# A change to a kernel

A Trainium2 kernel in Tile. Each change is traced through the code before it is run; then its result is given, and at the end why.

## The inputs

From the reference program:

~~~python
D_MODEL = 1024
BATCH = 1
SEQ = 512
DEPTH = 1
CTX_LEN = 256
GRID_W = 64
N_MOD = 6
EPS = 1e-6
LRU_WIDTH = 1024
LRU_BLOCKS = 8
LRU_BLOCK = LRU_WIDTH // LRU_BLOCKS
CONV_WIDTH = 4
CONV_LEFT = 2
LRU_C = 8.0
HG_HEADS = 8
HG_DK = 128
HG_DV = 128
HG_QK_WIDTH = HG_HEADS * HG_DK
HG_V_WIDTH = HG_HEADS * HG_DV
HG_CHUNK = 64
N_EXPERTS = 32
TOP_K = 4
D_FF = 1024
SWIGLU_LIMIT = 7.0
SWIGLU_ALPHA = 1.702
MOE_BLOCK = 128
IN_SIZES = (LRU_WIDTH, LRU_WIDTH, HG_QK_WIDTH, HG_QK_WIDTH, HG_QK_WIDTH, HG_V_WIDTH, HG_V_WIDTH, D_MODEL, D_MODEL)
IN_COLS = sum(IN_SIZES)
kernel_name = "hybrid_rglru_hgrn2_moe_dit_block"
_first_inputs = setup_inputs
_narrow_inputs = setup_inputs
~~~

The reference program's inputs, by name, type and shape:

~~~text
x: float32 [1, 512, 1024]
c: float32 [1, 1024]
ctx: float32 [1, 256, 1024]
c_ctx: float32 [1024]
ada_w: float32 [1, 1024, 6144]
ada_b: float32 [1, 6144]
norm1_g: float32 [1, 1024]
norm2_g: float32 [1, 1024]
w_in: float32 [1, 1024, 9216]
lru_conv_w: float32 [1, 4, 1024]
lru_conv_b: float32 [1, 1024]
lru_wa: float32 [1, 2, 8, 128, 128]
lru_ba: float32 [1, 2, 8, 128]
lru_wx: float32 [1, 2, 8, 128, 128]
lru_bx: float32 [1, 2, 8, 128]
lru_lam: float32 [1, 2, 1024]
hg_lb_logits: float32 [2, 1024]
hg_norm_g: float32 [1, 128]
w_branch_a: float32 [1, 1024, 1024]
w_branch_b: float32 [1, 1024, 1024]
w_out: float32 [1, 1024, 1024]
router_w: float32 [1, 1024, 32]
router_b: float32 [1, 32]
moe_w1: float32 [1, 32, 1024, 2048]
moe_b1: float32 [1, 32, 2048]
moe_w2: float32 [1, 32, 1024, 1024]
moe_b2: float32 [1, 32, 1024]
final_g: float32 [1024]
~~~

## The kernel

This version passes the check below. Parts that the changes do not touch are left out, as marked.

~~~python
from contextlib import ExitStack
import concourse.bass as bass
import concourse.tile as tile
from concourse import mybir
from concourse.masks import make_identity
F32 = mybir.dt.float32
F32R = mybir.dt.float32r
BF16 = mybir.dt.bfloat16
F16 = mybir.dt.float16
I32 = mybir.dt.int32
U8 = mybir.dt.uint8
AF = mybir.ActivationFunctionType
OP = mybir.AluOpType
AX = mybir.AxisListType
PSUM = bass.MemoryType.PSUM
P = 128
D = 1024
KT = D // P
T = 512
TT = T // P
C = 256
CT = C // P
H = 8
E = 32
EPS = 1e-6
GELU_C = 0.7978845608028654
TRASH = 4 * T
XS = 1024.0
GS = 16384.0
WB = 13
UG = 4
AHEAD = 9
LU = 1
UI = 2
LD = 2
def body(ctx, tc, a, out, dbg):
    nc = tc.nc
    V, S, G, PE = nc.vector, nc.scalar, nc.gpsimd, nc.tensor
    def pool(stack, name, bufs=1, **kw):
        return stack.enter_context(tc.tile_pool(name=name, bufs=bufs, reuse_waits="tile", **kw))
    cst = pool(ctx, "cst")
    ident = cst.tile([P, P], F32, name="ident")
    make_identity(nc, ident)
    ones = cst.tile([P, P], F32, name="ones")
    V.memset(ones, 1.0)
    epsc = cst.tile([P, 1], F32, name="epsc")
    V.memset(epsc, EPS)
    vecT = cst.tile([P, P], F32, name="vecT")
    sT = cst.tile([P, KT, 2], F32, name="sT")
    mod01 = cst.tile([P, 2, KT, 2], F32, name="mod01")
    scA = cst.tile([P, KT, 2], F32, name="scA")
    ngh = cst.tile([P, 1], F32, name="ngh")
    lbT = cst.tile([P, H], F32, name="lbT")
    omT = cst.tile([P, H], F32, name="omT")
    c2T = cst.tile([P, H], F32, name="c2T")
    lp = cst.tile([P, 16], F32, name="lp")
    ln = cst.tile([P, 16], F32, name="ln")
    bah = cst.tile([P, 32], F32, name="bah")
    m3T = cst.tile([P, KT], F32, name="m3T")
    m4T = cst.tile([P, KT], F32, name="m4T")
    b1d = tc.dram_tile([96, 2 * D], BF16, name="b1d")
    def newton_rstd(st, r, var, n):
        q = st.tile([P, n], F32, name="nr_q", bufs=2)
        S.activation(q, var, AF.Sqrt)
        V.reciprocal(r, q)
        V.tensor_mul(q, r, r)
        V.tensor_mul(q, q, var)
        V.tensor_scalar(q, q, -0.5, 1.5, op0=OP.mult, op1=OP.add)
        V.tensor_mul(r, r, q)
    def split(dst, src, tmp):
        for i in range(len(dst)):
            S.copy(dst[i], src)
            if i < len(dst) - 1:
                V.tensor_sub(tmp, src, dst[i])
                src = tmp
    pre = ExitStack()
    yst = ExitStack()
    wp = pool(pre, "wp", side="right")
    psA = pool(pre, "psA", 4, space=PSUM)
    psB = pool(pre, "psB", 4, space=PSUM)
    def bank(p=None, name="aux"):
        return (p or psB).tile([P, 512], F32, name=name)
    ybp = pool(yst, "ybp")
    yb = [ybp.tile([P, T], F32, name="yb", bufs=KT) for _ in range(KT)]
    hst = ExitStack()
    hp = pool(hst, "hp", side="right")
    hT = [hp.tile([P, KT, T], F32R, name=f"hT{i}") for i in range(2)]
    hcst = ExitStack()
    hcp = pool(hcst, "hcp", side="right")
    hcT = [hcp.tile([P, KT, C], F32R, name=f"hcT{i}") for i in range(2)]
    def wpiece(src, shape=None, dst=None, bufs=4):
        raw = wp.tile([P, 512], F32, name="w_raw", bufs=4)
        nc.sync.dma_start(raw if shape is None else raw.rearrange("p (s c) -> p s c", s=shape), src)
        hi = (dst or wp).tile([P, 512], F32R, name="w_hi", bufs=bufs)
        lo = (dst or wp).tile([P, 512], F32R, name="w_lo", bufs=bufs)
        S.copy(hi, raw)
        V.tensor_sub(lo, raw, hi.bitcast(F32))
        return hi, lo
    def mm3(acc, l, r, first, last):
        for i, (x, y) in enumerate(((l[0], r[0]), (l[0], r[1]), (l[1], r[0]))):
            PE.matmul(acc, x, y, start=first and i == 0, stop=last and i == 2)
    w_in = a["w_in"][0].rearrange("r (s c) -> r s c", c=D)
    def projection(cols, act, n=4, ctx_cols=0, tform=False, shape=None, ps=psA):
        accs = [bank(ps, "acc" if ps is psA else "aux") for _ in range(n)]
        caccs = [bank() for _ in range(CT)] if ctx_cols else []
        def step(k):
            w = wpiece(cols(k), shape)
            f, l = k == 0, k == KT - 1
            for c in range(n):
                cs = slice(c * P, (c + 1) * P)
                if tform:
                    mm3(accs[c], [h[:, k, cs] for h in act], w, f, l)
                else:
                    mm3(accs[c], [x[:, cs] for x in w], [h[k] if type(h) is list else h[:, k, :] for h in act], f, l)
            for c in range(len(caccs)):
                mm3(caccs[c], [h[:, k, c * P:(c + 1) * P] for h in hcT], w, f, l)
        return accs, caccs, step
    def project(*args, **kw):
        accs, caccs, step = projection(*args, **kw)
        for k in range(KT):
            step(k)
        return accs, caccs
    def win(s, c0):
        return lambda k: w_in[k * P:(k + 1) * P, s, c0:c0 + 512]
    mrow = {}
    with ExitStack() as st:
        s1 = pool(st, "s1")
        vec0 = s1.tile([24, P], F32, name="vec0")
        vec = s1.tile([P, P], F32, name="vec")
# ... lines 130 to 142 left out
        abias = s1.tile([1, 2 * D], F32, name="abias")
        G.dma_start(abias, a["ada_b"][:, 0:2 * D])
        xt = [s1.tile([P, D], F32, name=f"xt{t}") for t in range(TT + CT)]
# ... lines 146 to 149 left out
        def ada(half):
            for k in range(KT):
                aw[half, k] = s1.tile([P, 2, 512], F32, name="aw", bufs=8)
                nc.sync.dma_start(aw[half, k], adv[k * P:(k + 1) * P, 0:2, half])
# ... lines 154 to 159 left out
        th = s1.tile([P, 16], F32, name="th16")
# ... lines 161 to 163 left out
        ssq = s1.tile([P, TT + CT], F32, name="ssq")
        rst = s1.tile([P, TT + CT], F32, name="rst")
        junk = s1.tile([P, D], F32, name="junk")
        xT = s1.tile([P, KT, T], F32, name="xT")
        cT = s1.tile([P, KT, C], F32, name="cT")
        def tokens(lo, hi):
            for t in range(lo, hi):
                S.activation(junk, xt[t], AF.Square, accum_out=ssq[:, t:t + 1])
# ... lines 172 to 183 left out
        def modulation(half):
# ... lines 185 to 194 left out
            mr = s1.tile([P, 256], F32, name="mr", bufs=2)
# ... lines 196 to 208 left out
        def modulate(half, s):
            src, dst = ((xT, hT), (cT, hcT))[s]
            for k in range(half * 4, half * 4 + 4):
                A_, B_ = scA[:, k, s:s + 1], mod01[:, 0, k, s:s + 1]
                S.activation(dst[0][:, k, :], src[:, k, :], AF.Identity, scale=A_, bias=B_)
                V.tensor_scalar(src[:, k, :], src[:, k, :], A_, B_, op0=OP.mult, op1=OP.add)
                V.tensor_sub(dst[1][:, k, :], src[:, k, :], dst[0][:, k, :].bitcast(F32))
# ... lines 216 to 232 left out
        e2 = s1.tile([P, 2, H], F32, name="e2")
        lg = vecT[:, 112:128].rearrange("p (l g) -> p l g", l=2)
        mx = s1.tile([P, H], F32, name="mx")
# ... lines 236 to 243 left out
        z = s1.tile([P, 16], F32, name="z16")
        ss = s1.tile([P, 16], F32, name="ss16")
        lam = vecT[:, 64:80]
        S.activation(z, lam, AF.Abs)
        S.activation(z, z, AF.Exp, scale=-1.0 / 64)
        for _ in range(6):
# ... lines 250 to 260 left out
        V.scalar_tensor_tensor(lp, lp, 2.0, z, op0=OP.mult, op1=OP.add)
# ... lines 262 to 269 left out
    with ExitStack() as st:
        hg = pool(st, "hg")
        v = hg.tile([P, TT, D], F32, name="v")
        vc = hg.tile([P, CT, D], F32, name="vc")
        bm = [hg.tile([P, T], F32, name=f"bm{d}") for d in range(2)]
        tri = [hg.tile([P, P], U8, name=f"tri{d}") for d in range(2)]
        trn = [hg.tile([P, P], F32, name=f"trn{d}") for d in range(2)]
        sb = [[hg.tile([P, T], F32, name=f"sb{d}{i}") for i in range(2)] for d in range(2)]
        lbb = hg.tile([P, D], F32, name="lbb")
        c2b = hg.tile([P, D], F32, name="c2b")
        l3s = ExitStack()
        l3 = pool(l3s, "l3")
        with ExitStack() as s2:
            lt = pool(s2, "lt")
            for d in range(2):
                V.memset(bm[d], 1.0)
                V.memset(bm[d].rearrange("p (b c) -> p b c", c=P)[:, :, (0, P - 1)[d]:(0, P - 1)[d] + 1], 0.0)
                tf = lt.tile([P, P], F32, name="tf")
# ... lines 288 to 294 left out
        abt = [l3.tile([P, 512], F32, name=f"abt{i}") for i in range(2)]
# ... lines 296 to 298 left out
        b1q = l3.tile([96, 2 * D], BF16, name="b1q")
        for c0 in range(0, 2 * D, 512):
            cs = slice(c0, c0 + 512)
            b1t = l3.tile([E, 512], F32, name="b1t")
            b1u = l3.tile([E, 512], F32, name="b1u")
# ... lines 304 to 306 left out
        n2 = l3.tile([KT, P], F32, name="n2")
        S.dma_start(n2, a["norm2_g"][0].rearrange("(k p) -> k p", p=P))
        def modulation(n):
# ... lines 310 to 312 left out
            w = l3.tile([P, 2 * D], F32, name="aw2", bufs=2)
# ... lines 314 to 317 left out
            if k == KT - 1:
                mrow[i] = cst.tile([P, 512], F32, name=f"mrow{i}")
# ... lines 320 to 322 left out
        vproj.append(projection(win(5, 512), hT, ctx_cols=512, tform=True))
# ... lines 324 to 335 left out
        for src, dst in ((lbT, lbb), (c2T, c2b)):
            for half in range(2):
                pt = bank()
                for c in range(4):
                    dg = l3.tile([P, P], F32, name="dg", bufs=2)
# ... lines 341 to 343 left out
        for i, dst in ((0, m3T), (1, m4T)):
# ... lines 345 to 350 left out
        pt = bank()
# ... lines 352 to 357 left out
        def head(p, hh, u, k, q2, sg, S0):
# ... lines 359 to 362 left out
            for d in range(2):
# ... lines 364 to 366 left out
                gb = hw.tile([P, T], F32, name="gb")
# ... lines 368 to 372 left out
                Bt = hw.tile([P, T], F32, name="Bt")
                At = hw.tile([P, T], F32, name="At")
                Ot = hw.tile([P, TT, 2, 64], F32, name="Ot")
                Kt = hw.tile([P, T], F32, name="Kt")
                Gt = hw.tile([P, T], F32, name="Gt")
                eg = hw.tile([P, TT], F32, name="eg")
# ... lines 379 to 422 left out
                kt = hw.tile([P, 3 * P], F32, name="kt")
# ... lines 424 to 428 left out
                for i, b in enumerate(order):
# ... lines 430 to 433 left out
                    if i < 3:
                        sn = hw.tile([P, P], F32, name="sn", bufs=4)
                        V.scalar_tensor_tensor(sn, st_, eg[:, b:b + 1], up[:, i * P:(i + 1) * P], op0=OP.mult, op1=OP.add)
                        st_ = sn
            sq = hw.tile([P, T], F32, name="sq")
# ... lines 439 to 445 left out
            if "o" in dbg:
                od = hw.tile([P, T], F32, name="od")
                V.tensor_copy(od, o)
                nc.sync.dma_start(dbg["o"][:, h, :], od)
        for p in range(H // 2):
            accs, caccs = project(lambda k: w_in[k * P:(k + 1) * P, 3:5, p * 256:p * 256 + 256], hT, ctx_cols=512, shape=2)
            u = hg.tile([P, 4, T], F32, name="u")
            kk = hg.tile([P, 4, T], F32, name="kk")
# ... lines 454 to 461 left out
            uc = hg.tile([P, CT, 512], F32, name="uc")
            kc = hg.tile([P, CT, 512], F32, name="kc")
# ... lines 464 to 489 left out
            S0 = hg.tile([P, 4, P], F32, name="S0")
# ... lines 491 to 494 left out
            q2 = hg.tile([P, 2, T], F32, name="q2")
            sg = hg.tile([P, 2, T], F32, name="sg")
# ... lines 497 to 505 left out
    def halves(y, own, name, p):
        hi, lo = [], []
        for k in range(KT):
            hi.append((own if k else p).tile([P, T], F32R, name=name if k else "yhi", **({"bufs": KT} if k else {})))
            lo.append(p.tile([P, T], F32R, name="ylo", bufs=KT))
            S.copy(hi[k], y[k])
            V.tensor_sub(lo[k], y[k], hi[k].bitcast(F32))
        return hi, lo
    yap = pool(yst, "yap")
    ya = [yap.tile([P, T], F32, name="ya", bufs=KT) for _ in range(KT)]
    mp = pool(yst, "mp")
    thm = [mp.tile([P, KT, T], F32, name=f"thm{i}") for i in range(2)]
    with ExitStack() as st:
        rg = pool(st, "rg")
        W = C + T
# ... lines 521 to 523 left out
        for half in range(2):
            accs, caccs = project(win(0, half * 512), hT, ctx_cols=512)
            axc = axp.tile([P, CT, 512], F32, name="axc")
            for t in range(CT):
                (S.copy if t % 2 else V.tensor_copy)(axc[:, t, :], caccs[t])
            for c in range(4):
# ... lines 530 to 533 left out
                u = rg.tile([P, W], F32, name="ru", bufs=8)
# ... lines 535 to 546 left out
        def lru(g):
            u = us[g]
            wg = rg.tile([P, 2, 2, P], F32, name="wg", bufs=2)
            for i, n in enumerate(("lru_wa", "lru_wx")):
                nc.sync.dma_start(wg[:, i], a[n][0, :, g].rearrange("d i j -> i d j"))
            rt = rg.tile([P, 2, W], F32, name="rt")
            it = rg.tile([P, 2, W], F32, name="it")
            mt = rg.tile([P, 2, W], F32, name="mt")
            for d in range(2):
# ... lines 556 to 568 left out
                a2 = rg.tile([P, W], F32, name="a2")
# ... lines 570 to 572 left out
            hs = rg.tile([P, 2, W], F32, name="hs")
# ... lines 574 to 583 left out
        def merge_gate(i, half):
            accs, _ = project(win(7 + i, half * 512), hT)
            for c in range(4):
                S.activation(thm[i][:, half * 4 + c, :], accs[c], AF.Tanh, scale=0.5)
        def branch_gate(half):
            accs, _ = project(win(1, half * 512), hT)
            for c in range(4):
                g = half * 4 + c
                x = accs[c]
                t1 = rg.tile([P, T], F32, name="ge1", bufs=2)
                S.activation(t1, x, AF.Square)
                V.tensor_scalar(t1, t1, GELU_C * 0.044715, GELU_C, op0=OP.mult, op1=OP.add)
                V.tensor_mul(t1, t1, x)
                S.activation(t1, t1, AF.Tanh)
                V.scalar_tensor_tensor(t1, t1, 1.0, x, op0=OP.add, op1=OP.mult)
                V.scalar_tensor_tensor(ya[g], t1, 0.5, ya[g], op0=OP.mult, op1=OP.mult)
        def branch(i, half, y, ps=psA):
            w, th = (("w_branch_a", thm[0]), ("w_branch_b", thm[1]))[i]
            accs, _ = project(lambda k: a[w][0, k * P:(k + 1) * P, half * 512:half * 512 + 512], y, ps=ps)
            for c in range(4):
                j = half * 4 + c
                V.scalar_tensor_tensor(th[:, j, :], th[:, j, :], 1.0, accs[c], op0=OP.add, op1=OP.mult)
        for g in range(8):
            lru(g)
# ... lines 608 to 613 left out
        branch_gate(1)
        branch(1, 1, yz, psB)
        if "ya" in dbg:
            for k in range(KT):
                nc.sync.dma_start(dbg["ya"][:, k], ya[k])
    hst.close()
    op_ = pool(pre, "op", side="right")
    wo = pool(pre, "wo", side="right")
    mg = [op_.tile([P, KT, T], F32R, name=f"mg{i}") for i in range(2)]
    with ExitStack() as st:
        bp = pool(st, "bp")
        yz = halves(ya, yap, "ya", bp)
        for half in range(2):
            branch(0, half, yz)
            for j in range(half * 4, half * 4 + 4):
                V.tensor_add(thm[0][:, j, :], thm[0][:, j, :], thm[1][:, j, :])
                S.copy(mg[0][:, j, :], thm[0][:, j, :])
                V.tensor_sub(mg[1][:, j, :], thm[0][:, j, :], mg[0][:, j, :].bitcast(F32))
    if "mg" in dbg:
        nc.sync.dma_start(dbg["mg"], thm[0])
    yst.close()
    mo = pool(ctx, "mo")
    base = mo.tile([P, TT, D], F32, name="base")
    hp2 = [mo.tile([P, TT, D], F16, name=f"hp{i}") for i in range(2)]
    m5b = mo.tile([P, D], F32, name="row", bufs=1)
    v8 = mo.tile([P, TT, 8], F32, name="v8")
    o4 = mo.tile([P, TT, 4, E], F32, name="o4")
    m5g = mo.tile([P, 256], F32, name="m5g")
    L = mo.tile([P, TT, E], F32, name="L")
    Gd = mo.tile([P, TT, E], F32, name="Gd")
    info = mo.tile([P, TT, E, 5], F16, name="info")
    pos = mo.tile([P, TT, E], F32, name="pos")
    cnt = mo.tile([1, E + 1], I32, name="cnt")
    more = mo.tile([1, E], I32, name="more")
    gT = mo.tile([P, P], F32, name="gT")
    b2 = mo.tile([P, D], F32, name="b2")
    b1p = mo.tile([96, 2 * D], BF16, name="b1p")
    sel = mo.tile([96, E], BF16, name="sel")
    acc = tc.dram_tile([TRASH + P, 256], F32, name="acc")
    av = acc[0:TRASH, :].rearrange("(t p g) c -> t p (g c)", p=P, g=4)
    V.memset(sel, 0.0)
    for i in range(3):
        G.affine_select(out=sel[32 * i:32 * i + 32, :], in_=ones[32 * i:32 * i + 32, :E], pattern=[[-1, E]], base=0,
                        channel_multiplier=1, compare_op=OP.is_equal, fill=0.0)
    with ExitStack() as st:
        wk = pool(st, "wk", 2)
        zt = wk.tile([P, 256], F32, name="zt", bufs=1)
        V.memset(zt, 0.0)
        G.dma_start(acc[TRASH:, :], zt)
        m2b = wk.tile([P, D], F32, name="m2b", bufs=1)
        for hf in range(2):
            hs_ = slice(hf * 512, (hf + 1) * 512)
            G.partition_broadcast(m2b[:, hs_], mrow[0][32 * hf:32 * hf + 1, :], channels=P)
            G.partition_broadcast(m5b[:, hs_], mrow[1][64 + 32 * hf:65 + 32 * hf, :], channels=P)
        V.tensor_scalar_mul(m2b, m2b, 0.5)
        for g in range(4):
            V.tensor_scalar_mul(m5g[32 * g:32 * g + 32, :], m5b[32 * g:32 * g + 32, 256 * g:256 * g + 256], 0.5 / GS)
        io32 = wk.tile([P, E], F32, name="io32", bufs=1)
        G.iota(io32, [[1, E]], base=0, channel_multiplier=0, allow_small_or_imprecise_dtypes=True)
        onesb = wk.tile([P, P], BF16, name="onesb", bufs=1)
        V.memset(onesb, 1.0)
        before = wk.tile([P, P], BF16, name="before", bufs=1)
        G.affine_select(out=before, in_=onesb, pattern=[[1, P]], base=0, channel_multiplier=-1,
                        compare_op=OP.is_gt, fill=0.0)
        wos = [[wpiece(a["w_out"][0, k * P:(k + 1) * P, hf * 512:(hf + 1) * 512],
                       **({} if k < 2 else {"dst": wo, "bufs": 2 * KT - 4})) for hf in range(2)] for k in range(KT)]
        for t in range(TT):
            nc.sync.dma_start(base[:, t, :], a["x"][0, t * P:(t + 1) * P, :])
        rw = wk.tile([P, KT, E], F32, name="rw", bufs=1)
        S.dma_start(rw, a["router_w"][0].rearrange("(k p) e -> p k e", p=P))
        rb = wk.tile([P, E], F32, name="rb", bufs=1)
        S.dma_start(rb, a["router_b"].to_broadcast([P, E]))
# ... lines 686 to 688 left out
        i8 = wk.tile([P, TT, 8], mybir.dt.uint32, name="i8", bufs=1)
        fi = wk.tile([P, TT, 4], F32, name="fi", bufs=1)
        mk = wk.tile([P, TT, E], F32, name="mk", bufs=1)
        mkb = wk.tile([P, TT, E], BF16, name="mkb", bufs=1)
        def wout(po, t, hf, ks):
            for k in ks:
                mm3(po, [m[:, k, t * P:(t + 1) * P] for m in mg], wos[k][hf], k == 0, k == KT - 1)
        pos_ = {}
        for t in range(TT):
            if t % 2 == 0:
                for u in (t, t + 1):
                    for hf in range(2):
                        pos_[u, hf] = bank(psA, "acc")
                        if t == 0:
                            wout(pos_[u, hf], u, hf, range(4))
            if t == 0:
                pt = bank()
                for k in range(KT):
                    PE.matmul(pt[:, :E], m3T[:, k:k + 1].to_broadcast([P, P]), rw[:, k, :], start=k == 0, stop=k == KT - 1)
                V.tensor_add(rb, rb, pt[:, :E])
                V.tensor_mul(rw, rw, m4T[:, :, None].to_broadcast([P, KT, E]))
                V.tensor_scalar_mul(m4T, m4T, 1.0 / XS)
            for hf in range(2):
                wout(pos_[t, hf], t, hf, range(4 if t < 2 else 0, KT))
                hs_ = slice(hf * 512, (hf + 1) * 512)
                tmp = wk.tile([P, 512], F32, name="otmp")
                V.tensor_mul(tmp, pos_[t, hf], m2b[:, hs_])
                V.tensor_add(base[:, t, hs_], base[:, t, hs_], tmp)
            h2T = wk.tile([P, KT, P], F32, name="h2T", bufs=2)
            var = wk.tile([P, 2], F32, name="var")
            for hf in range(2):
                hs_ = slice(hf * 512, (hf + 1) * 512)
                pt = bank()
                for k in range(4):
                    PE.transpose(pt[:, k * P:(k + 1) * P], base[:, t, hf * 512 + k * P:hf * 512 + (k + 1) * P], ident)
                (S.copy if hf else V.tensor_copy)(h2T[:, hf * 4:hf * 4 + 4, :].rearrange("p k t -> p (k t)"), pt)
                sq = wk.tile([P, 512], F32, name="sq", bufs=1)
                S.activation(sq, base[:, t, hs_], AF.Square, accum_out=var[:, hf:hf + 1])
            V.tensor_add(var[:, 0:1], var[:, 0:1], var[:, 1:2])
            V.tensor_scalar(var[:, 0:1], var[:, 0:1], 1.0 / D, EPS, op0=OP.mult, op1=OP.add)
            r = wk.tile([P, 1], F32, name="rs")
            newton_rstd(wk, r, var[:, 0:1], 1)
            if "x1" in dbg:
                nc.sync.dma_start(dbg["x1"][t * P:(t + 1) * P, :], base[:, t, :])
            pl = bank()
            for k in range(KT):
                PE.matmul(pl[:, :E], h2T[:, k, :], rw[:, k, :], start=k == 0, stop=k == KT - 1)
            V.scalar_tensor_tensor(L[:, t, :], pl[:, :E], r, rb, op0=OP.mult, op1=OP.add)
            V.max(v8[:, t, :], L[:, t, :])
            V.max_index(i8[:, t, :], v8[:, t, :], L[:, t, :])
            V.tensor_copy(fi[:, t, :], i8[:, t, 0:4])
            V.tensor_tensor(o4[:, t], io32[:, None, :].to_broadcast([P, 4, E]), fi[:, t, :, None].to_broadcast([P, 4, E]),
                            op=OP.is_equal)
            V.tensor_reduce(mk[:, t, :], o4[:, t].rearrange("p k e -> p e k"), axis=AX.X, op=OP.add)
            V.tensor_copy(mkb[:, t, :], mk[:, t, :])
            pp = bank()
            for t2 in range(t + 1):
                PE.matmul(pp[:, :E], before if t2 == t else onesb, mkb[:, t2, :], start=t2 == 0, stop=t2 == t)
            V.scalar_tensor_tensor(pos[:, t, :], pp[:, :E], 1.0, mk[:, t, :], op0=OP.add, op1=OP.mult)
            V.tensor_scalar_add(pos[:, t, :], pos[:, t, :], -1.0)
            xh = wk.tile([P, D], F32, name="xh")
            V.tensor_scalar_mul(r, r, XS)
            S.mul(xh, base[:, t, :], r)
            split([h[:, t, :] for h in hp2], xh, wk.tile([P, D], F32, name="hr", bufs=1))
        if "logits" in dbg:
            nc.sync.dma_start(dbg["logits"].rearrange("(a p) e -> p a e", p=P), L)
        pn = bank()
        for t in range(TT):
            PE.matmul(pn[:, :E], onesb, mkb[:, t, :], start=t == 0, stop=t == TT - 1)
        V.tensor_copy(cnt[:, :E], pn[0:1, :E])
        V.tensor_reduce(cnt[:, E:E + 1], pn[0:1, :E], axis=AX.X, op=OP.max)
        mf = wk.tile([1, 2, E], F32, name="mf", bufs=1)
        V.tensor_scalar(mf[:, 0], pn[0:1, :E], 64.0, None, op0=OP.is_gt)
        for b in range(3, 5):
            V.tensor_scalar(mf[:, 1], pn[0:1, :E], 32.0 * b, None, op0=OP.is_gt)
            V.tensor_add(mf[:, 0], mf[:, 0], mf[:, 1])
        V.tensor_copy(more, mf[:, 0])
    pre.close()
    with ExitStack() as st:
        ew = pool(st, "ew", side="right")
        ek = pool(st, "ek", 2)
        ps = pool(st, "ps", 2, space=PSUM)
        B = 32
        NB = 5
        iota = ek.tile([P, P * NB], F16, name="iota", bufs=1)
        G.iota(iota, [[B, NB], [0, 4], [1, B]], base=0, channel_multiplier=0, allow_small_or_imprecise_dtypes=True)
        pid4 = ek.tile([P, 1], F32, name="pid4", bufs=1)
        G.iota(pid4, [[0, 1]], base=0, channel_multiplier=4, allow_small_or_imprecise_dtypes=True)
        tr0 = ek.tile([P, 1], F32, name="tr0", bufs=1)
        gp = ek.tile([P, 1], F32, name="gp", bufs=1)
        G.iota(tr0, [[0, 1]], base=TRASH, channel_multiplier=1, allow_small_or_imprecise_dtypes=True)
        for g in range(4):
            V.memset(gp[B * g:B * g + B, :], float(g))
        V.tensor_sub(gp, gp, tr0)
        GR = [slice(B * g, B * g + B) for g in range(4)]
        def gates():
            ex = ek.tile([P, TT, 4], F32, name="ex", bufs=1)
            V.tensor_sub(ex, v8[:, :, 0:4], v8[:, :, 0:1].to_broadcast([P, TT, 4]))
            S.activation(ex, ex, AF.Exp)
            og = ek.tile([P, TT, 4, E], F32, name="og", bufs=1)
            den = ek.tile([P, TT, 1], F32, name="den", bufs=1)
            V.tensor_reduce(den, ex, axis=AX.X, op=OP.add)
            V.reciprocal(den, den)
            V.tensor_mul(ex, ex, den.to_broadcast([P, TT, 4]))
            for t in range(TT):
                V.tensor_mul(og[:, t], o4[:, t], ex[:, t, :, None].to_broadcast([P, 4, E]))
            V.tensor_reduce(Gd, og.rearrange("p t k e -> p t e k"), axis=AX.X, op=OP.add)
            for t in range(TT):
                V.tensor_scalar_add(info[:, t, :, 0], pid4.to_broadcast([P, E]), 4.0 * P * t)
            V.memset(info[:, :, :, 1:2], 1.0)
            gr = ek.tile([P, TT, E], F32, name="gr", bufs=1)
            V.tensor_scalar_mul(o4[:, :, 0], Gd, GS)
            split([info[:, :, :, 2 + i] for i in range(3)], o4[:, :, 0], gr)
            pt = ps.tile([P, 512], F32, name="aux")
            PE.transpose(pt[:, :P], Gd.rearrange("p t e -> p (t e)"), ident)
            V.tensor_copy(gT, pt[:, :P])
        def rows(nb):
            hts = [ek.tile([P, KT, B * min(2, nb - b)], F32, name=f"ht{b}", bufs=1 if b else 2) for b in range(0, nb, 2)]
            ats = [ek.tile([P, 256], F32, name=f"at{b}", bufs=1) for b in range(nb)]
            return hts, ats, ek.tile([P, nb], I32, name=f"idx{nb}", bufs=3), ek.tile([P, nb], F32, name=f"gv{nb}", bufs=3)
        def part(hts, b):
            return hts[b // 2][:, :, B * (b % 2):B * (b % 2) + B]
        def pick(nb, sel_pos):
            oh = ek.tile([P, TT, nb * P], F16, name=f"oh{nb}", bufs=1)
            for t in range(TT):
                V.tensor_scalar(oh[:, t], iota[:, :nb * P], sel_pos(t), None, op0=OP.is_equal)
            return oh
        def gather(oh, b, ht):
            n = ht.shape[-1]
            slots = oh.rearrange("p t (b g s) -> p t b g s", g=4, s=B)[:, :, b:b + n // B, 0]
            pg = ps.tile([P, KT, n], F32, name="aux")
            for k in range(KT):
                for t in range(TT):
                    for i in range(2):
                        PE.matmul(pg[:, k, :], hp2[i][:, t, k * P:(k + 1) * P], slots[:, t],
                                  start=t == 0 and i == 0, stop=t == TT - 1 and i == 1)
            V.tensor_mul(ht, pg, m4T[:, :, None].to_broadcast([P, KT, n]))
            V.tensor_add(ht, ht, m3T[:, :, None].to_broadcast([P, KT, n]))
        def place(e, oh, b0, nb, idx, gv):
            pi = ps.tile([P, nb, 5], F32, name="pi", bufs=1)
            for b in range(nb):
                for t in range(TT):
                    PE.matmul(pi[:, b, :], oh[:, t, P * (b0 + b):P * (b0 + b) + P], info[:, t, e, :],
                              start=t == 0, stop=t == TT - 1)
            tt = ek.tile([P, nb], F32, name=f"tt{nb}")
            V.tensor_scalar(tt, pi[:, :, 1], gp, tr0, op0=OP.mult, op1=OP.add)
            V.tensor_add(idx[:, b0:b0 + nb], tt, pi[:, :, 0])
            V.tensor_reduce(gv[:, b0:b0 + nb], pi[:, :, 2:5], axis=AX.X, op=OP.add)
        def w1(e, k):
            w = ew.tile([P, 2 * D], F32, name="w", bufs=WB)
            nc.sync.dma_start(w, a["moe_w1"][0, e, k * P:(k + 1) * P, :])
            return w
        def w2(e, k):
            w = ew.tile([P, 2, D], F32, name="w", bufs=WB)
            for i in range(2):
                nc.sync.dma_start(w[:, i, :], a["moe_w2"][0, e, (2 * k + i) * P:(2 * k + i + 1) * P, :])
            return w
        def up(e, k, w, ht, q):
            of = lambda x, g: x.rearrange("p (i g c) -> p g i c", g=4, c=64)[:, g]
            for g in range(4):
                if k == 0:
                    PE.matmul(q[GR[g], :], sel[:, e:e + 1].to_broadcast([96, B]), of(b1p, g), start=True, stop=False,
                              tile_position=(0, B * g))
                PE.matmul(q[GR[g], :], ht[:, k, :], of(w, g), start=False, stop=k == KT - 1, tile_position=(0, B * g))
        def swiglu(q, at):
            qv = q.rearrange("p (j two) -> p j two", two=2)
            hg, th, hu = (ek.tile([P, 256], F32, name=n) for n in ("hg", "th", "hu"))
            V.tensor_scalar_min(hg, qv[:, :, 0], 7.0)
            S.activation(th, hg, AF.Tanh, scale=0.851)
            V.tensor_scalar(hu, qv[:, :, 1], 7.0, -7.0, op0=OP.min, op1=OP.max)
            V.scalar_tensor_tensor(hu, hu, 1.0, hg, op0=OP.add, op1=OP.mult)
            V.scalar_tensor_tensor(hu, th, 1.0, hu, op0=OP.add, op1=OP.mult)
            V.transpose(at, hu)
        def down(k, w, at, y):
            for g in range(4):
                PE.matmul(y[GR[g], :], at[:, k * B:(k + 1) * B], w[:, g * 256:(g + 1) * 256],
                          start=k == 0, stop=k == KT - 1, tile_position=(0, B * g))
        def put(y, idx, gv):
            yo = ek.tile([P, 256], F32, name="yo", bufs=8)
            V.scalar_tensor_tensor(yo, y, gv, m5g, op0=OP.mult, op1=OP.mult)
            G.indirect_dma_start(out=acc, out_offset=bass.IndirectOffsetOnAxis(ap=idx, axis=0),
                                 in_=yo, in_offset=None, compute_op=OP.add)
        parts = [(f, e, k) for e in range(E) for f, n in ((w1, KT), (w2, KT // 2)) for k in range(n)]
        held = []
        def weights(n):
            need = min(n + AHEAD - len(held), len(parts))
            for _ in range(max(0, need)):
                f, e, k = parts[0]
                del parts[0]
                held.append(f(e, k))
            ws = held[:n]
            del held[:n]
            return ws
        weights(0)
        cv = nc.values_load_multi_w_load_instructions(more[0:1, 0:E], min_val=0, max_val=NB - 2)[1]
        ET = mybir.EngineType
        def more_of(e, *engines):
            return tc.Switch({x: cv[e] for x in engines}, NB - 1)
        def bias():
            for hf in range(2):
                hs_ = slice(hf * 512, (hf + 1) * 512)
                for t in range(TT):
                    ts_ = slice(E * t, E * t + E)
                    pb = ps.tile([P, 512], F32, name="aux")
                    PE.matmul(pb, gT[ts_, :], b2[ts_, hs_], start=True, stop=True, tile_position=(E * t, 0))
                    tmp = ek.tile([P, 512], F32, name="btmp")
                    V.tensor_mul(tmp, pb, m5b[:, hs_])
                    V.tensor_add(base[:, t, hs_], base[:, t, hs_], tmp)
            for t in range(TT):
                G.dma_start(av[t], base[:, t, :])
            S.dma_start(fg, a["final_g"][None, :].to_broadcast([P, D]))
        fg = mo.tile([P, D], F32, name="row", bufs=1)
        def both(steps, f, lead):
            for i in range(len(steps) + lead):
                if i < len(steps):
                    f(steps[i], 0)
                if i >= lead:
                    f(steps[i - lead], 1)
        def ready(e, first=None):
            tiles = rows(NB)
            oh = pick(NB, lambda t: pos[:, t, e:e + 1])
            gather(oh, 0, tiles[0][0])
            if first:
                first()
            place(e, oh, 0, 2, *tiles[2:])
            return tiles, oh
        with tc.manual_schedule(engines={ET.PE}):
            nxt = ready(0, gates)
            for e in range(E):
                (hts, ats, idx, gv), oh = nxt
                qs = [ps.tile([P, 512], F32, name="q") for _ in range(2)]
                qs += [ps.tile([P, 512], F32, name="r", bufs=3) for _ in range(NB - 2)]
# ... lines 921 to 949 left out
                ys = [ps.tile([P, 256], F32, name="q") for b in range(2)]
                ys += [ps.tile([P, 256], F32, name="r", bufs=3) for _ in range(NB - 2)]
# ... lines 952 to 963 left out
        LAST = B * NB
        with tc.If(nc.values_load(cnt[0:1, E:E + 1], min_val=0, max_val=T) > LAST):
            for e in range(E):
                ce = nc.values_load(cnt[0:1, e:e + 1], min_val=0, max_val=T)
                with tc.If(ce > LAST):
                    left = ek.tile([P, TT], F32, name="left", bufs=1)
                    V.tensor_scalar_add(left, pos[:, :, e], -float(LAST))
                    with tc.For_i(0, (ce - (LAST - 2 * B + 1)) // (2 * B), 1):
# ... lines 972 to 976 left out
                        qs = [ps.tile([P, 512], F32, name="q") for _ in range(2)]
# ... lines 978 to 983 left out
                        ys = [ps.tile([P, 256], F32, name="q") for _ in range(2)]
# ... lines 985 to 991 left out
    with ExitStack() as st:
# ... lines 993 to 995 left out
        for t in range(TT):
            y = base[:, t, :]
            sq = fp.tile([P, D], F32, name="fsq")
            var = fp.tile([P, 1], F32, name="fvar")
            r = fp.tile([P, 1], F32, name="fr")
# ... lines 1001 to 1005 left out
INS = ["x", "c", "ctx", "c_ctx", "ada_w", "ada_b", "norm1_g", "norm2_g", "w_in", "lru_conv_w", "lru_conv_b",
       "lru_wa", "lru_ba", "lru_wx", "lru_bx", "lru_lam", "hg_lb_logits", "hg_norm_g", "w_branch_a", "w_branch_b",
       "w_out", "router_w", "router_b", "moe_w1", "moe_b1", "moe_w2", "moe_b2", "final_g"]
def kernel(**inputs):
# ... lines 1010 to 1014 left out
    for name in INS:
        x = np.ascontiguousarray(inputs[name])
        arrays[f"in_{name}_dram"] = x
        args[name] = nc.dram_tensor(f"in_{name}_dram", x.shape, mybir.dt.from_np(x.dtype), kind="ExternalInput").ap()
    out = nc.dram_tensor("out_0_dram", (1, T, D), F32, kind="ExternalOutput").ap()
# ... lines 1020 to 1024 left out
~~~

## The check

Each version is built for the chip and then run in the instruction-level simulator with its race detector on. The run must end, and the outputs must be finite and agree with the reference within bounds. A version can fail by a data race, a semaphore race, a deadlock, NaN or inf, wrong values, a read of memory that it has not written, or a refusal by the build. The simulator fills memory that was never written with NaN and refuses most reads of bytes that still belong to an earlier tile. Tile gives a tile its slot at its first write; tiles of one tag take their slots in the order in which the code first writes them, while other ready work may be reordered; a deadlock over slots is found when the kernel is built.

## Change 1, to the kernel above

~~~diff
--- before.py
+++ after.py
@@ -27,9 +27,11 @@
 TRASH = 4 * T
 XS = 1024.0
 GS = 16384.0
-WB = 13
+WA = 6
+WL = 7
 UG = 4
 AHEAD = 9
+KS = 6
 LU = 1
 UI = 2
 LD = 2
@@ -88,11 +90,13 @@
     hcst = ExitStack()
     hcp = pool(hcst, "hcp", side="right")
     hcT = [hcp.tile([P, KT, C], F32R, name=f"hcT{i}") for i in range(2)]
-    def wpiece(src, shape=None, dst=None, bufs=4):
+    def wpiece(src, shape=None, scale=None):
         raw = wp.tile([P, 512], F32, name="w_raw", bufs=4)
         nc.sync.dma_start(raw if shape is None else raw.rearrange("p (s c) -> p s c", s=shape), src)
-        hi = (dst or wp).tile([P, 512], F32R, name="w_hi", bufs=bufs)
-        lo = (dst or wp).tile([P, 512], F32R, name="w_lo", bufs=bufs)
+        if scale is not None:
+            G.tensor_mul(raw, raw, scale)
+        hi = wp.tile([P, 512], F32R, name="w_hi", bufs=4)
+        lo = wp.tile([P, 512], F32R, name="w_lo", bufs=4)
         S.copy(hi, raw)
         V.tensor_sub(lo, raw, hi.bitcast(F32))
         return hi, lo
@@ -618,8 +622,15 @@
                 nc.sync.dma_start(dbg["ya"][:, k], ya[k])
     hst.close()
     op_ = pool(pre, "op", side="right")
-    wo = pool(pre, "wo", side="right")
     mg = [op_.tile([P, KT, T], F32R, name=f"mg{i}") for i in range(2)]
+    m2b = op_.tile([P, D], F32, name="m2b")
+    rw = op_.tile([P, KT, E], F32, name="rw")
+    rb = op_.tile([P, E], F32, name="rb")
+    for hf in range(2):
+        G.partition_broadcast(m2b[:, hf * 512:(hf + 1) * 512], mrow[0][32 * hf:32 * hf + 1, :], channels=P)
+    G.tensor_scalar_mul(m2b, m2b, 0.5)
+    S.dma_start(rw, a["router_w"][0].rearrange("(k p) e -> p k e", p=P))
+    S.dma_start(rb, a["router_b"].to_broadcast([P, E]))
     with ExitStack() as st:
         bp = pool(st, "bp")
         yz = halves(ya, yap, "ya", bp)
@@ -629,8 +640,12 @@
                 V.tensor_add(thm[0][:, j, :], thm[0][:, j, :], thm[1][:, j, :])
                 S.copy(mg[0][:, j, :], thm[0][:, j, :])
                 V.tensor_sub(mg[1][:, j, :], thm[0][:, j, :], mg[0][:, j, :].bitcast(F32))
-    if "mg" in dbg:
-        nc.sync.dma_start(dbg["mg"], thm[0])
+        pt = bank()
+        for k in range(KT):
+            PE.matmul(pt[:, :E], m3T[:, k:k + 1].to_broadcast([P, P]), rw[:, k, :], start=k == 0, stop=k == KT - 1)
+        V.tensor_add(rb, rb, pt[:, :E])
+        V.tensor_mul(rw, rw, m4T[:, :, None].to_broadcast([P, KT, E]))
+        V.tensor_scalar_mul(m4T, m4T, 1.0 / XS)
     yst.close()
     mo = pool(ctx, "mo")
     base = mo.tile([P, TT, D], F32, name="base")
@@ -655,17 +670,43 @@
     for i in range(3):
         G.affine_select(out=sel[32 * i:32 * i + 32, :], in_=ones[32 * i:32 * i + 32, :E], pattern=[[-1, E]], base=0,
                         channel_multiplier=1, compare_op=OP.is_equal, fill=0.0)
-    with ExitStack() as st:
-        wk = pool(st, "wk", 2)
-        zt = wk.tile([P, 256], F32, name="zt", bufs=1)
+    moe = ExitStack()
+    ek = pool(moe, "ek", 2)
+    early = pool(moe, "early")
+    places = [(early, f"w{i}") for i in range(WA)]
+    turn = [0]
+    def place_w(shape):
+        p, n = places[turn[0] % len(places)]
+        turn[0] += 1
+        return p.tile(shape, F32, name=n, tag=n)
+    def w1(e, k):
+        w = place_w([P, 2 * D])
+        nc.sync.dma_start(w, a["moe_w1"][0, e, k * P:(k + 1) * P, :])
+        return w
+    def w2(e, k):
+        w = place_w([P, 2, D])
+        for i in range(2):
+            nc.sync.dma_start(w[:, i, :], a["moe_w2"][0, e, (2 * k + i) * P:(2 * k + i + 1) * P, :])
+        return w
+    parts = [(f, e, k) for e in range(E) for f, n in ((w1, KT), (w2, KT // 2)) for k in range(n)]
+    held = []
+    def load(n):
+        for _ in range(min(n, len(parts))):
+            f, e, k = parts[0]
+            del parts[0]
+            held.append(f(e, k))
+    def weights(n):
+        load(n + AHEAD - len(held))
+        ws = held[:n]
+        del held[:n]
+        return ws
+    if True:
+        wk = ek
+        zt = wk.tile([P, 256], F32, name="zt", tag="at1", bufs=1)
         V.memset(zt, 0.0)
         G.dma_start(acc[TRASH:, :], zt)
-        m2b = wk.tile([P, D], F32, name="m2b", bufs=1)
         for hf in range(2):
-            hs_ = slice(hf * 512, (hf + 1) * 512)
-            G.partition_broadcast(m2b[:, hs_], mrow[0][32 * hf:32 * hf + 1, :], channels=P)
-            G.partition_broadcast(m5b[:, hs_], mrow[1][64 + 32 * hf:65 + 32 * hf, :], channels=P)
-        V.tensor_scalar_mul(m2b, m2b, 0.5)
+            G.partition_broadcast(m5b[:, hf * 512:(hf + 1) * 512], mrow[1][64 + 32 * hf:65 + 32 * hf, :], channels=P)
         for g in range(4):
             V.tensor_scalar_mul(m5g[32 * g:32 * g + 32, :], m5b[32 * g:32 * g + 32, 256 * g:256 * g + 256], 0.5 / GS)
         io32 = wk.tile([P, E], F32, name="io32", bufs=1)
@@ -675,14 +716,8 @@
         before = wk.tile([P, P], BF16, name="before", bufs=1)
         G.affine_select(out=before, in_=onesb, pattern=[[1, P]], base=0, channel_multiplier=-1,
                         compare_op=OP.is_gt, fill=0.0)
-        wos = [[wpiece(a["w_out"][0, k * P:(k + 1) * P, hf * 512:(hf + 1) * 512],
-                       **({} if k < 2 else {"dst": wo, "bufs": 2 * KT - 4})) for hf in range(2)] for k in range(KT)]
         for t in range(TT):
-            nc.sync.dma_start(base[:, t, :], a["x"][0, t * P:(t + 1) * P, :])
-        rw = wk.tile([P, KT, E], F32, name="rw", bufs=1)
-        S.dma_start(rw, a["router_w"][0].rearrange("(k p) e -> p k e", p=P))
-        rb = wk.tile([P, E], F32, name="rb", bufs=1)
-        S.dma_start(rb, a["router_b"].to_broadcast([P, E]))
+            S.dma_start(base[:, t, :], a["x"][0, t * P:(t + 1) * P, :])
         S.dma_start(b1p, b1d)
         for t in range(TT):
             S.dma_start(b2[E * t:E * t + E, :], a["moe_b2"][0])
@@ -690,49 +725,49 @@
         fi = wk.tile([P, TT, 4], F32, name="fi", bufs=1)
         mk = wk.tile([P, TT, E], F32, name="mk", bufs=1)
         mkb = wk.tile([P, TT, E], BF16, name="mkb", bufs=1)
-        def wout(po, t, hf, ks):
-            for k in ks:
-                mm3(po, [m[:, k, t * P:(t + 1) * P] for m in mg], wos[k][hf], k == 0, k == KT - 1)
-        pos_ = {}
-        for t in range(TT):
-            if t % 2 == 0:
-                for u in (t, t + 1):
-                    for hf in range(2):
-                        pos_[u, hf] = bank(psA, "acc")
-                        if t == 0:
-                            wout(pos_[u, hf], u, hf, range(4))
-            if t == 0:
-                pt = bank()
-                for k in range(KT):
-                    PE.matmul(pt[:, :E], m3T[:, k:k + 1].to_broadcast([P, P]), rw[:, k, :], start=k == 0, stop=k == KT - 1)
-                V.tensor_add(rb, rb, pt[:, :E])
-                V.tensor_mul(rw, rw, m4T[:, :, None].to_broadcast([P, KT, E]))
-                V.tensor_scalar_mul(m4T, m4T, 1.0 / XS)
+        pw = [[bank(*((psA, "acc") if t < 2 else (psB, "aux"))) for hf in range(2)] for t in range(TT)]
+        wos = {}
+        def wout(t, hf, k):
+            mm3(pw[t][hf], [m[:, k, t * P:(t + 1) * P] for m in mg], wos[k, hf], k == 0, k == KT - 1)
+        for k in range(KT):
             for hf in range(2):
-                wout(pos_[t, hf], t, hf, range(4 if t < 2 else 0, KT))
                 hs_ = slice(hf * 512, (hf + 1) * 512)
-                tmp = wk.tile([P, 512], F32, name="otmp")
-                V.tensor_mul(tmp, pos_[t, hf], m2b[:, hs_])
-                V.tensor_add(base[:, t, hs_], base[:, t, hs_], tmp)
-            h2T = wk.tile([P, KT, P], F32, name="h2T", bufs=2)
+                wos[k, hf] = wpiece(a["w_out"][0, k * P:(k + 1) * P, hs_], scale=m2b[:, hs_])
+                if (2 * k + hf) % 2 == 1 and len(held) < WA:
+                    load(1)
+                if k < KS:
+                    for t in range(TT):
+                        wout(t, hf, k)
+        def rest(t):
+            for hf in range(2):
+                for k in range(KS, KT):
+                    wout(t, hf, k)
+                hs_ = slice(hf * 512, (hf + 1) * 512)
+                V.tensor_add(base[:, t, hs_], base[:, t, hs_], pw[t][hf])
+        h2T, rs = {}, {}
+        def turned(t):
             var = wk.tile([P, 2], F32, name="var")
             for hf in range(2):
                 hs_ = slice(hf * 512, (hf + 1) * 512)
-                pt = bank()
+                sq = wk.tile([P, 512], BF16, name="sq", tag="hg", bufs=2)
+                S.activation(sq, base[:, t, hs_], AF.Square, accum_out=var[:, hf:hf + 1])
+                pt = bank(psA, "acc")
                 for k in range(4):
                     PE.transpose(pt[:, k * P:(k + 1) * P], base[:, t, hf * 512 + k * P:hf * 512 + (k + 1) * P], ident)
-                (S.copy if hf else V.tensor_copy)(h2T[:, hf * 4:hf * 4 + 4, :].rearrange("p k t -> p (k t)"), pt)
-                sq = wk.tile([P, 512], F32, name="sq", bufs=1)
-                S.activation(sq, base[:, t, hs_], AF.Square, accum_out=var[:, hf:hf + 1])
+                h2T[t, hf] = wk.tile([P, 512], F32, name="h2T", tag="btmp" if hf else "ht0", bufs=2)
+                (S.copy if hf else V.tensor_copy)(h2T[t, hf], pt)
             V.tensor_add(var[:, 0:1], var[:, 0:1], var[:, 1:2])
             V.tensor_scalar(var[:, 0:1], var[:, 0:1], 1.0 / D, EPS, op0=OP.mult, op1=OP.add)
-            r = wk.tile([P, 1], F32, name="rs")
-            newton_rstd(wk, r, var[:, 0:1], 1)
+            rs[t] = wk.tile([P, 1], F32, name="rs")
+            newton_rstd(wk, rs[t], var[:, 0:1], 1)
             if "x1" in dbg:
                 nc.sync.dma_start(dbg["x1"][t * P:(t + 1) * P, :], base[:, t, :])
-            pl = bank()
+        def route(t):
+            r = rs[t]
+            pl = bank(psA, "acc")
             for k in range(KT):
-                PE.matmul(pl[:, :E], h2T[:, k, :], rw[:, k, :], start=k == 0, stop=k == KT - 1)
+                PE.matmul(pl[:, :E], h2T[t, k // 4][:, k % 4 * P:(k % 4 + 1) * P], rw[:, k, :], start=k == 0,
+                          stop=k == KT - 1)
             V.scalar_tensor_tensor(L[:, t, :], pl[:, :E], r, rb, op0=OP.mult, op1=OP.add)
             V.max(v8[:, t, :], L[:, t, :])
             V.max_index(i8[:, t, :], v8[:, t, :], L[:, t, :])
@@ -741,18 +776,27 @@
                             op=OP.is_equal)
             V.tensor_reduce(mk[:, t, :], o4[:, t].rearrange("p k e -> p e k"), axis=AX.X, op=OP.add)
             V.tensor_copy(mkb[:, t, :], mk[:, t, :])
-            pp = bank()
+            pp = bank(psA, "acc")
             for t2 in range(t + 1):
                 PE.matmul(pp[:, :E], before if t2 == t else onesb, mkb[:, t2, :], start=t2 == 0, stop=t2 == t)
             V.scalar_tensor_tensor(pos[:, t, :], pp[:, :E], 1.0, mk[:, t, :], op0=OP.add, op1=OP.mult)
             V.tensor_scalar_add(pos[:, t, :], pos[:, t, :], -1.0)
-            xh = wk.tile([P, D], F32, name="xh")
             V.tensor_scalar_mul(r, r, XS)
-            S.mul(xh, base[:, t, :], r)
-            split([h[:, t, :] for h in hp2], xh, wk.tile([P, D], F32, name="hr", bufs=1))
+            for hf in range(2):
+                hs_ = slice(hf * 512, (hf + 1) * 512)
+                xh = wk.tile([P, 512], F32, name="xh", tag=("og", "oh2")[hf], bufs=1)
+                S.mul(xh, base[:, t, hs_], r)
+                split([h[:, t, hs_] for h in hp2], xh, wk.tile([P, 512], F32, name="hr", tag="ht2", bufs=1))
+        for t in range(TT + 2):
+            if t < TT:
+                rest(t)
+            if 0 < t <= TT:
+                turned(t - 1)
+            if t > 1:
+                route(t - 2)
         if "logits" in dbg:
             nc.sync.dma_start(dbg["logits"].rearrange("(a p) e -> p a e", p=P), L)
-        pn = bank()
+        pn = bank(psA, "acc")
         for t in range(TT):
             PE.matmul(pn[:, :E], onesb, mkb[:, t, :], start=t == 0, stop=t == TT - 1)
         V.tensor_copy(cnt[:, :E], pn[0:1, :E])
@@ -764,9 +808,10 @@
             V.tensor_add(mf[:, 0], mf[:, 0], mf[:, 1])
         V.tensor_copy(more, mf[:, 0])
     pre.close()
-    with ExitStack() as st:
-        ew = pool(st, "ew", side="right")
-        ek = pool(st, "ek", 2)
+    with moe as st:
+        for n in (3, 4):
+            p = pool(st, f"late{n}", side="right")
+            places += [(p, f"v{n}{i}") for i in range(n)]
         ps = pool(st, "ps", 2, space=PSUM)
         B = 32
         NB = 5
@@ -834,15 +879,6 @@
             V.tensor_scalar(tt, pi[:, :, 1], gp, tr0, op0=OP.mult, op1=OP.add)
             V.tensor_add(idx[:, b0:b0 + nb], tt, pi[:, :, 0])
             V.tensor_reduce(gv[:, b0:b0 + nb], pi[:, :, 2:5], axis=AX.X, op=OP.add)
-        def w1(e, k):
-            w = ew.tile([P, 2 * D], F32, name="w", bufs=WB)
-            nc.sync.dma_start(w, a["moe_w1"][0, e, k * P:(k + 1) * P, :])
-            return w
-        def w2(e, k):
-            w = ew.tile([P, 2, D], F32, name="w", bufs=WB)
-            for i in range(2):
-                nc.sync.dma_start(w[:, i, :], a["moe_w2"][0, e, (2 * k + i) * P:(2 * k + i + 1) * P, :])
-            return w
         def up(e, k, w, ht, q):
             of = lambda x, g: x.rearrange("p (i g c) -> p g i c", g=4, c=64)[:, g]
             for g in range(4):
@@ -868,18 +904,7 @@
             V.scalar_tensor_tensor(yo, y, gv, m5g, op0=OP.mult, op1=OP.mult)
             G.indirect_dma_start(out=acc, out_offset=bass.IndirectOffsetOnAxis(ap=idx, axis=0),
                                  in_=yo, in_offset=None, compute_op=OP.add)
-        parts = [(f, e, k) for e in range(E) for f, n in ((w1, KT), (w2, KT // 2)) for k in range(n)]
-        held = []
-        def weights(n):
-            need = min(n + AHEAD - len(held), len(parts))
-            for _ in range(max(0, need)):
-                f, e, k = parts[0]
-                del parts[0]
-                held.append(f(e, k))
-            ws = held[:n]
-            del held[:n]
-            return ws
-        weights(0)
+        load(WL)
         cv = nc.values_load_multi_w_load_instructions(more[0:1, 0:E], min_val=0, max_val=NB - 2)[1]
         ET = mybir.EngineType
         def more_of(e, *engines):
~~~

### Trace

1. Hunks in order.
- Constants: `WB` goes; `WA = 6`, `WL = 7`, `KS = 6` arrive.
- `wpiece`: loses `dst`/`bufs`, gains `scale` with a Pool multiply in place on `raw`.
- `op_`: pool `wo` goes; `m2b`, `rw`, `rb` move in with `mg`.
- Router bias matmul moves ahead of `yst.close()`; the `dbg["mg"]` dump goes.
- `ek` and `early` open while `pre` is live; weight loading moves there, one tag per slot.
- `wk = ek`: temporaries borrow tags `at1`, `hg`, `btmp`, `ht0`, `og`, `oh2`, `ht2`.
- `base` loads move from sync to ScalarE.
- w_out becomes k-outer over eight banks, then `rest`, `turned`, `route` are pipelined.
- `late3`, `late4` replace `ew`; `load(WL)` replaces `weights(0)`.

2. Is the Pool multiply legal? `G.tensor_mul(raw, raw, scale)` has `raw` and `m2b[:, hs_]`, both SBUF F32 [128,512]. No PSUM is involved. `m2b` is written by two broadcasts and then halved before the first `wpiece` with a scale. Other calls pass no scale. Tile orders Pool, ScalarE and VectorE on `raw`. Legal.

3. Does moving the gate keep values? Before: `pos_ * m2b` with m2b halved. Now each column of w_out is scaled by the same halved row, and `rest` adds `pw` to `base`. This is algebraically equal, and the hi/lo split follows the scaling, so precision is preserved.

4. Are the wpiece slots enough? `w_hi` and `w_lo` have four slots each. For k = 0..5 each piece is consumed at once by four `wout` calls. Pieces (6,0), (6,1), (7,0), (7,1) wait for `rest`: exactly four, with no fifth requested. `rest(0)` through `rest(3)` read them with no new allocation. No cycle.

5. PSUM. `pw[0]`, `pw[1]` take four `acc` banks; `pw[2]`, `pw[3]` take four `aux` banks. The earlier `pt = bank()` is read by `V.tensor_add(rb, ...)` before `aux` is rewritten, so it frees. First writes at k = 0: hf0 for t 0..3, then hf1. Each group has its own bank, so interleaved start flags do not clear each other's bits. `turned(0)` comes after `rest(0)` and `rest(1)`, whose adds free all four `acc` banks. Later `pt`, `pl`, `pp`, `pn` cycle through those.

6. h2T slots. `turned(t-1)` precedes `route(t-2)`. At loop t=2, h2T for tokens 1 and 0 are live: two slots of `ht0` and two of `btmp`. At t=3, `turned(2)` replaces token 0's, already read by `route(0)`. `rs` has two slots under the same rotation. At t=5 only `route(3)` runs. The order is free of a cycle.

7. Scratch tags. `xh` under `og` and `oh2` with bufs=1 is [P,512] F32 = 2048 B; `og` and `oh2` are 2048 B too. `hr` under `ht2` is 2048 B. `sq` is BF16 [512] = 1024 B, equal to `hg`; its squares are discarded, and `accum_out` is F32. The Trainium skill's ScalarE activation tables page says the accumulator adds the fp32 results, so the narrow output does not coarsen it.

8. Router constants. `rw` is multiplied by m4T and then m4T is scaled by 1/XS, in the old order. `rb` gets m3T·rw before the scaling of rw. Intact.

9. Weight ring. In the k loop `(2*k+hf) % 2 == 1` holds at hf=1, so six loads use w0..w5. `load(7)` uses indices 6..12 once `places` has 13 entries. At the fourteenth load, 13 % 13 = 0 returns to w0, the oldest part. `weights(n)` with 13 held gives a non-positive count for n up to 4, hence an empty range. The reuse distance is 13, as with `WB = 13`. The hidden call sites did not change.

10. Space now: `early`, `ek`, `mo`, `cst`, `wp`, `op_` are live together, unlike before. Bytes per partition:
- cst: ident, ones, vecT 1536; small tiles 736; two mrow 4096. Sum 6368.
- mo: base 16384, hp 16384, row 4096, v8 128, o4 2048, m5g 1024, L/Gd/pos 1536, info 1280, cnt 160, more 128, gT 512, b2 4096, b1p 4096, sel 64. Sum 51936.
- ek: at0..at4 5120; hg/th/hu twice 6144; btmp 4096; ht0 4096; ht2 2048; ht4 1024; og 2048; oh2 2048; oh5 5120; iota 1280; yo 8192; gr 512. Sum 41728. Router temporaries (io32, onesb, before, i8, fi, mk, mkb, var, rs, nr_q, mf) 2048; ex, den, pid4, tr0, gp, idx, gv, tt, left about 800. Sum about 44500.
- early: 6 × 8192 = 49152.
- Left side: about 152000.
- wp: 3 tags × 4 × 2048 = 24576. op_: 32768 + 4096 + 1024 + 128 = 38016. Right side: 62592.
Total about 214550.

11. The limit: the Trainium skill's SBUF page gives 224 KiB active minus 16 KiB descriptor scratch, about 208 KiB = 212992. The sum is over by about 1550 bytes. Can an overcount explain it? The small ek items of the expert phase (ex to left) total about 800, so removing them all does not close it. Every large item comes from a printed shape. `pre.close()` comes after the router code, so `wp` and `op_` cannot be gone when `early` is written by `load(1)`.

12. Cross-check with the passing code: expert phase 6368 + 51936 + about 42450 + 13 × 8192 = 207250, which fits. Its w_out phase had `wo` at 49152 but neither `ek` nor `early`. The new late phase is 152000 + 57344 = 209344, which fits. Only the overlap phase exceeds. The lines that construct `nc` are left out, so a smaller scratch there cannot be excluded.

13. Other places. `zt` under `at1` is read by its DMA before `at1` is reused, ordered by tile release. The `late` pools lie over `wp` and `op_`, whose last readers are the w_out matmuls; Tile tracks those. `base` reaches `rest` through a tracked DMA.

14. Weighing. Dataflow, banks, tags and ring all close. The remaining fault is a build-time refusal for SBUF space when `early` joins `ek`, `mo`, `wp` and `op_`. It would come before any run. The margin is narrow and the tag sharing suggests a layout fitted to the limit, so confidence is moderate. Forecast: the build refuses for lack of space.

Verdict before the run: the build refuses it (chance of passing: 45 in 100).

### Result

The version was refused by the build.

~~~text
ValueError: Not enough space for pool "early" with 48 kb per partition, max_allocated=0 in MemoryType.SB. There was 46.25 kb per partition left
  Pool allocated at kernel.py:42
  line 1045, in kernel: with tile.TileContext(nc) as tc, ExitStack() as ctx:
~~~

## Trying a fix

Steps 10 and 11 found this: "early" asks for six 8192-byte slots, 48 kb, beside "ek", "mo", "wp" and "op_", and 46.25 kb is left. The shortage is 1.75 kb. `m2b` takes 4 kb of "op_", while the 5 kb `oh5` slot of "ek" is idle.

~~~diff
--- before.py
+++ after.py
@@ -624,10 +624,6 @@
     op_ = pool(pre, "op", side="right")
     mg = [op_.tile([P, KT, T], F32R, name=f"mg{i}") for i in range(2)]
-    m2b = op_.tile([P, D], F32, name="m2b")
     rw = op_.tile([P, KT, E], F32, name="rw")
     rb = op_.tile([P, E], F32, name="rb")
-    for hf in range(2):
-        G.partition_broadcast(m2b[:, hf * 512:(hf + 1) * 512], mrow[0][32 * hf:32 * hf + 1, :], channels=P)
-    G.tensor_scalar_mul(m2b, m2b, 0.5)
     S.dma_start(rw, a["router_w"][0].rearrange("(k p) e -> p k e", p=P))
     S.dma_start(rb, a["router_b"].to_broadcast([P, E]))
@@ -703,4 +699,8 @@
     if True:
         wk = ek
+        m2b = wk.tile([P, D], F32, name="m2b", tag="oh5", bufs=1)
+        for hf in range(2):
+            G.partition_broadcast(m2b[:, hf * 512:(hf + 1) * 512], mrow[0][32 * hf:32 * hf + 1, :], channels=P)
+        G.tensor_scalar_mul(m2b, m2b, 0.5)
         zt = wk.tile([P, 256], F32, name="zt", tag="at1", bufs=1)
         V.memset(zt, 0.0)
~~~

"op_" shrinks by 4 kb and "ek" does not grow, as `m2b` is 4096 bytes in a 5120-byte slot, so 50.25 kb stands against 48. The first `oh5` write follows the last scaled w_out piece, so the shared tag closes no cycle. The late pools need 56 kb where about 59 remain. Left is the risk of a second fault in the new w_out order or the weight slots that the refusal hid. Chance of passing: 80 in 100.

The patched version passed the check.

The run confirms that `m2b` in the `oh5` slot closes the shortage and that no second fault was hidden for the check. It does not confirm the predicted 50.25 kb, since a pass prints no total, and the patched version was not run on a chip. The patch cures the fault. It gives up one part of the change: the broadcast and halving of `m2b` are no longer issued ahead of the last `branch(0, half, yz)` calls.

## Why change 1 failed

The deciding rule is that pools open together must fit in one partition. The size left for `early` is in the message, and the Trainium skill's SBUF page gives about 208 KiB usable. Before the change the w_out phase was protected because `ek` and `ew` opened only after `pre.close()`, when `wp` and the right-side pools were gone.

On a chip. The build refuses this version, so no program exists and nothing reaches a chip.

The trace in hindsight. Steps 10 and 11 decided it, by adding up `early`, `ek`, `mo`, `cst`, `wp` and `op_` before `pre.close()`. Their cause is the real one.

Step 11's "over by about 1550 bytes" is too low: the message gives 49152 − 47360 = 1792. The printed lines do not pin down the difference.

The result settles step 12's doubt whether a smaller scratch reserve saves the layout: it does not. Step 13 is wrong that the w_out matmuls are the last readers of `wp` and `op_`: this change puts `rw` and `rb` into `op_`, and `route` reads them after those matmuls, still before `pre.close()`. Step 9 leans on left-out call sites. The patched version passed, so the refusal hid no second fault that the check finds.

To carry over. When a change opens a later phase's pools before the earlier ones close, add up every pool live at that moment in padded bytes, and count each temporary that has its own tag in a long-lived pool as permanent.
